# A change to a kernel

A Trainium2 kernel in raw Bass. Each change is traced through the code before it is run; then its result is given, and at the end why.

## The inputs

From the reference program:

~~~python
D_MODEL = 1024
BATCH = 1
SEQ = 1024
DEPTH = 2
MLA_HEADS = 4
MLA_Q_LORA = 256
MLA_KV_LORA = 128
MLA_NOPE = 64
MLA_ROPE = 32
MLA_V = 64
ROPE_THETA = 10000.0
LRU_WIDTH = 256
LRU_BLOCKS = 4
LRU_BLOCK_W = LRU_WIDTH // LRU_BLOCKS
CONV_WIDTH = 4
LRU_C = 8.0
SB_HEADS = 4
SB_HD = 64
HG_HEADS = 4
HG_DK = 64
HG_DV = 64
HG_CHUNK = 64
Q_BLOCK = 128
GROUP_W = MLA_HEADS * MLA_V
D_MIX = MLA_HEADS * MLA_V + LRU_WIDTH + SB_HEADS * SB_HD + HG_HEADS * HG_DV
FFN_HIDDEN = -(-8 * D_MODEL // (3 * 256)) * 256
NORM_EPS = 1e-6
MASK_VALUE = -1e30
LB_FLOOR = 1e-30
IN_WIDTHS = (MLA_Q_LORA, MLA_KV_LORA, MLA_ROPE,
             LRU_WIDTH, LRU_WIDTH,
             SB_HEADS * SB_HD, SB_HEADS * SB_HD, SB_HEADS * SB_HD,
             HG_HEADS * HG_DK, HG_HEADS * HG_DK, HG_HEADS * HG_DV, HG_HEADS * HG_DV)
D_IN = sum(IN_WIDTHS)
kernel_name = 'hybrid_parallel_mla_rglru_stickbreak_hgrn2'
~~~

The reference program's inputs, by name, type and shape:

~~~text
x: float32 [1, 1024, 1024]
positions: int32 [1, 1024]
ln1_g: float32 [2, 1024]
w_in: float32 [2, 1024, 2720]
mla_q_norm_g: float32 [2, 256]
mla_w_uq: float32 [2, 256, 384]
mla_kv_norm_g: float32 [2, 128]
mla_w_ukv: float32 [2, 128, 512]
lru_conv_w: float32 [2, 4, 256]
lru_conv_b: float32 [2, 256]
lru_w_a: float32 [2, 4, 64, 64]
lru_b_a: float32 [2, 256]
lru_w_x: float32 [2, 4, 64, 64]
lru_b_x: float32 [2, 256]
lru_lambda: float32 [2, 256]
hgrn_lb_logits: float32 [2, 256]
hgrn_norm_g: float32 [2, 256]
group_norm_g: float32 [2, 3, 256]
w_out: float32 [2, 1024, 1024]
ln2_g: float32 [2, 1024]
w_ffn_gate: float32 [2, 1024, 2816]
w_ffn_up: float32 [2, 1024, 2816]
w_ffn_down: float32 [2, 2816, 1024]
final_norm_g: float32 [1024]
~~~

## The kernel

This version passes the check below. Parts that the changes do not touch are left out, as marked.

~~~python
import math
import numpy as np
import concourse.bass as bass
from concourse import mybir
from contextlib import ExitStack
F32 = mybir.dt.float32
F32R = mybir.dt.float32r
I32 = mybir.dt.int32
U8 = mybir.dt.uint8
ACT = mybir.ActivationFunctionType
ALU = mybir.AluOpType
AX = mybir.AxisListType
P = 128
D = 1024
S = 1024
# ... lines 16 to 20 left out
Q_LORA, KV_LORA, NOPE, ROPE, HD = 256, 128, 64, 32, 64
# ... lines 22 to 24 left out
LRU_C = 8.0
# ... lines 26 to 28 left out
NCH = S // P
LEVELS = 7
D_IN = 2720
C_CQ, C_CKV, C_ROPE, C_X, C_GATE = 0, 256, 384, 416, 672
C_SBQ, C_SBK, C_SBV = 928, 1184, 1440
C_HQ, C_HF, C_HI, C_HG = 1696, 1952, 2208, 2464
MLA_SCALE = (NOPE + ROPE) ** -0.5
SB_SCALE = HD ** -0.5
LN_FLOOR = 2.0 ** -60
LN_SCALE = 1e15
# ... lines 39 to 52 stand in the diff
    with ctx:
        base = (nc.sbuf_base + 31) // 32 * 32
        cursor = [base]
        def fixed(name, shape, dtype=F32):
            size = math.prod(shape[1:]) * (1 if dtype == U8 else 4)
            t = nc.alloc_sbuf_tensor_at(name, shape, dtype, offset=cursor[0])
            cursor[0] += (size + 31) // 32 * 32
            return t
        CO = fixed("constants", [P, K_N])
# ... lines 62 to 68 stand in the diff
        WA = fixed("w_a_blocks", [P, P])
        WX = fixed("w_x_blocks", [P, P])
        RT = fixed("rope", [P, S])
        raw = [fixed(f"w_raw{i}", [P, 1024]) for i in range(2)]
        whi = [fixed(f"w_hi{i}", [P, 1024], F32R) for i in range(2)]
        wlo = [fixed(f"w_lo{i}", [P, 1024], F32R) for i in range(2)]
        NM = fixed("mla_neg_max", [P, 2, 2])
        RSUM = fixed("mla_row_sum", [P, 4, 2])
        GMS = fixed("group_mean_sq", [P, 2, TT])
        RS = fixed("rs", [P, S])
# ... lines 79 to 85 left out
        def at_r(name, kb, shape, dtype=F32):
            return nc.alloc_sbuf_tensor_at(name, shape, dtype, offset=R0 + kb * KB)
# ... lines 88 to 90 left out
        YC = at_r("y_c", 24, [P, TT, GROUP_W])
        h = at_r("h", 32, [P, KT, S])
        ps = ctx.enter_context(nc.psum_tensor("ps", [P, 8, HALF], F32))
        def pair(p, rows=slice(0, P)):
            return ps[rows, 2 * p:2 * p + 2, :]
        def wide(ap):
            return ap.rearrange("p (b n) -> p b n", b=2)
# ... lines 98 to 100 left out
        def sem(name):
            s = ctx.enter_context(nc.semaphore(name))
            names.append(s)
            return s
# ... lines 105 to 108 left out
        raw_loaded = sems("raw_loaded", 2)
        hi_split = sem("hi_split")
        slot_split = sem("slot_split")
        proj_done = sem("proj_done")
        bank_free = sems("pair_free", 4)
        small_loaded = sem("small_loaded")
# ... lines 115 to 120 left out
        dve_step = sem("dve_step")
# ... lines 122 to 124 left out
        def load_slot(sp, n, parts):
            if n >= 4:
                sp.wait_ge(slot_split, n - 3)
            for dst, src in parts:
                sp.dma_start(dst, src).then_inc(raw_loaded[n % 2], 16)
        def split_slot(pool, n, dmas, jobs, width=1024):
            i = n % 2
            pool.wait_ge(raw_loaded[i], 16 * dmas)
            if jobs:
                pool.wait_ge(proj_done, jobs)
            nc.gpsimd.tensor_tensor(whi[i][:, 0:width], raw[i][:, 0:width], ones[:, 0:1].broadcast_to([P, width]),
                                    ALU.mult).then_inc(hi_split, 1)
            pool.wait_ge(hi_split, n - 1)
            nc.gpsimd.tensor_tensor(wlo[i][:, 0:width], raw[i][:, 0:width],
                                    whi[i][:, 0:width].bitcast(F32),
                                    ALU.subtract).then_inc(slot_split, 1)
# ... lines 141 to 158 left out
        def project_slot(pe, n, job, p, before_k=None, order=None):
            if n >= 2:
                pe.wait_ge(slot_split, n - 1)
            last = product(pe, 2 * p, slot_lhs(n), u_rhs, KT, before_k, order)
            if job is not None:
                last.then_inc(proj_done, 1)
        def norm_sems(name):
            return tuple(sem(f"{name}_{part}") for part in ("sq", "acc", "hi", "lo"))
        def norm_act(act, F, m, SQ, hi, gain):
# ... lines 168 to 170 left out
            nc.scalar.activation(SQ[m % 2][:, :], h[:, m, :], ACT.Square).then_inc(sq, 1)
            nc.scalar.activation(hi, h[:, m, :], ACT.Copy, scale=gain).then_inc(hi_done, 1)
        def norm_pool(pool, F, m, SQ, ACC):
# ... lines 174 to 179 left out
            nc.gpsimd.tensor_tensor(ACC[:, :], SQ[0][:, :] if m == 1 else ACC[:, :], SQ[m % 2][:, :],
                                    ALU.add).then_inc(acc, 1)
# ... lines 182 to 192 left out
        def norm_rs(act, p, read):
            nc.scalar.activation(wide(RS[:, :]), pair(p), ACT.Ln, scale=1.0 / D,
                                 bias=eps[:, 0:1]).then_inc(read[0], 1)
            act.wait_ge(*read)
            nc.scalar.activation(RS[:, :], RS[:, :], ACT.Exp, scale=-0.5).then_inc(rstd_ready, 1)
        def ln1(m):
            return vecs[:, V_LN1 + m:V_LN1 + m + 1]
        def load_bd_slots(sp, row0):
            for n, c in enumerate((C_HF, C_HQ)):
                src = w_in[row0:row0 + D, c:c + P].rearrange("(k p) c -> p k c", p=P)
                sp.dma_start(raw[n][:, :].rearrange("p (k c) -> p k c", c=P), src).then_inc(raw_loaded[n], 16)
        XIN = [at_u(f"x_in{i}", 32 + 4 * i, [P, D]) for i in range(TT)]
        XSQ = [at_u(f"x_sq{i}", 4 * i, [P, D]) for i in range(2)]
        RD = at_r("rs_diagonal", 64, [P, TT, P])
# ... lines 207 to 212 stand in the diff
        RK = at_r("turns", 88, [64, S])
        x_loaded = sems("x_loaded", TT)
# ... lines 215 to 219 left out
        pos_done = sem("pos_done")
        norm0 = norm_sems("norm0")
# ... lines 222 to 233 stand in the diff
                    sp.dma_start(XIN[t][:, :], x[t * P:(t + 1) * P, :]).then_inc(x_loaded[t], 16)
                    if t == 1:
# ... lines 236 to 241 left out
            def _(pool):
# ... lines 243 to 245 left out
                for n in range(2):
                    split_slot(pool, n + 2, 1, 0)
            @block.vector
            def _(dve):
# ... lines 250 to 256 stand in the diff
                def step(ins):
                    nonlocal n
                    n += 1
                    ins.then_inc(lb_step, 1)
                    dve.wait_ge(lb_step, n)
                w = lambda i, a=0, b=2: LW[:, i, a:b]
                step(nc.vector.tensor_tensor(w(1), w(0), w(0, 2, 4), ALU.max))
                step(nc.vector.tensor_tensor(w(2), w(0), w(1), ALU.subtract))
                step(nc.vector.tensor_tensor(w(2, 2, 4), w(0, 2, 4), w(1), ALU.subtract))
# ... lines 266 to 287 left out
                def turn(ins):
                    nonlocal r
                    r += 1
                    ins.then_inc(rope_step, 1)
                    dve.wait_ge(rope_step, r)
                dve.wait_ge(pos_done, 1)
                turn(nc.vector.tensor_scalar(wide(AN[:, :]), pair(2, slice(0, 64)), CO[0:64, K_FREQ:K_FREQ + 1],
                                             None, ALU.mult))
                turn(nc.vector.tensor_scalar(RK[:, :], AN[:, :], 1.0 / (2 * math.pi), ROUND, ALU.mult, ALU.add))
                turn(nc.vector.tensor_scalar(RK[:, :], RK[:, :], ROUND, None, ALU.subtract))
# ... lines 298 to 303 stand in the diff
                    ident.rearrange("p (o c) -> p o c", o=1).broadcast_to([P, TT, P]), ALU.mult).then_inc(rs_diag, 1)
# ... lines 305 to 307 left out
                turn(nc.vector.tensor_scalar(RT[32:64, :], RT[32:64, :], CO[32:64, K_SIGN:K_SIGN + 1], None,
# ... lines 309 to 314 stand in the diff
                act.wait_ge(lb_step, 15)
                nc.scalar.activation(LW[:, 7:10, :], LW[:, 7:10, :], ACT.Ln).then_inc(ready0, 1)
                for t in range(TT):
# ... lines 318 to 320 left out
                    nc.scalar.activation(XSQ[t % 2][:, :], XIN[t][:, :], ACT.Square,
                                         accum_out=XMS[:, t:t + 1]).then_inc(x_sq, 1)
                    act.wait_ge(proj_done, t + 1)
                    nc.scalar.activation(
                        h[:, :, t * P:(t + 1) * P],
                        pair(t % 2).rearrange("p b (k t) -> p (b k) t", t=P), ACT.Copy).then_inc(h_written, 1)
                act.wait_ge(x_sq, TT)
                nc.scalar.activation(XMS[:, :], XMS[:, :], ACT.Ln, scale=1.0 / D, bias=eps[:, 0:1]).then_inc(x_rs, 1)
                act.wait_ge(x_rs, 1)
                nc.scalar.activation(XMS[:, :], XMS[:, :], ACT.Exp, scale=-0.5).then_inc(x_rs, 1)
                act.wait_ge(h_written, TT)
                for m in range(KT):
                    nc.scalar.activation(uhi[:, m, :], h[:, m, :], ACT.Copy, scale=ln1(m)).then_inc(norm0[2], 1)
                act.wait_ge(ms_done, 1)
                nc.scalar.activation(wide(RS[:, :]), pair(3), ACT.Copy).then_inc(rs_part, 1)
                act.wait_ge(rope_step, 7)
                nc.scalar.activation(RK[0:32, :], AN[0:32, :], ACT.Abs).then_inc(act_step, 1)
                act.wait_ge(act_step, 1)
                nc.scalar.activation(RT[0:32, :], RK[0:32, :], ACT.Sin, scale=-1.0,
                                     bias=half_pi[0:32, 0:1]).then_inc(ready0, 1)
# ... lines 341 to 347 stand in the diff
                    last = nc.tensor.matmul(ps[0:64, 4 + half, :], ones[0:1, 0:64],
                                            PF[0:1, half * HALF:(half + 1) * HALF], start=True, stop=True)
                last.then_inc(pos_done, 1)
                for t in range(TT):
# ... lines 352 to 358 left out
                    last.then_inc(proj_done, 1)
# ... lines 360 to 369 left out
                pe.wait_ge(slot_split, 1)
                product(pe, 0, slot_lhs(0), u_rhs, KT, before)
        end_of_block()
        bF, bT, bB, bM, bK, bCUM, bQ, bG, bV = (
# ... lines 374 to 378 left out
        EC = at_r("exp_cum", 68, [P, S])
        ST = at_r("states", 72, [P, NCH, P])
        XP = at_r("x_padded", 76, [P, S + 4])
        XC = at_r("x_conv", 81, [P, S])
        GT = at_r("gate", 85, [P, S])
        TR = at_r("rec_gate", 89, [P, S])
        TI = at_r("in_gate", 93, [P, S])
        GE = at_r("gelu", 97, [P, S])
        TH = at_r("tanh_log_a", 56, [P, S])
# ... lines 388 to 394 stand in the diff
        key_ready = sem("key_ready")
        f_soft2 = sem("f_soft2")
        logf_ready = sem("logf_ready")
        cum_ready = sem("cum_ready")
# ... lines 399 to 406 left out
        ec_ready = sem("ec_ready")
# ... lines 408 to 420 left out
        o_ready = sem("o_ready")
# ... lines 422 to 433 stand in the diff
        gelu_sq = sem("gelu_sq")
        gelu_in = sem("gelu_in")
# ... lines 436 to 438 left out
        def group_bd(l, pr):
            slots = [C_HF, C_HQ, C_HG, C_HI, C_X, C_GATE]
            def chunks(t, n=P):
                return t[:, :].rearrange("p (c t) -> p c t", t=n)
            def col(i):
                return pv[:, i:i + 1]
            with nc.Block() as block:
                @block.sync
                def _(sp):
# ... lines 448 to 452 left out
                    for n, (of_pair, of_latent) in ((6, (C_HF + P, C_CQ)), (7, (C_HQ + P, C_CQ + P))):
                        src = w_in[bass.ds(l * D, D), bass.ds(pr * (of_latent - of_pair) + of_pair, P)]
                        load_slot(sp, n, [(raw[n % 2][:, :].rearrange("p (k c) -> p k c", c=P),
                                           src.rearrange("(k p) c -> p k c", p=P))])
                    for W, src in ((WA, w_a), (WX, w_x)):
                        for j in range(2):
                            at = slice(64 * j, 64 * j + 64)
                            sp.dma_start(W[at, at], src[bass.ds((l * 4 + pr * 2 + j) * 64, 64), :])\
                                .then_inc(gate_loaded, 16)
                @block.gpsimd
                def _(pool):
# ... lines 464 to 476 stand in the diff
                        if chunk == 0:
# ... lines 478 to 502 left out
                    pe.wait_ge(bank_free[1], 2)
# ... lines 504 to 510 stand in the diff
                                                   bV[:, c * P:(c + 1) * P], ident)
                    last.then_inc(vT_done, 1)
                    pe.wait_ge(gate_loaded, 64)
                    pe.wait_ge(conv_step, 4)
# ... lines 515 to 538 left out
                    pe.wait_ge(gates_read, 2)
# ... lines 540 to 562 left out
                            last.then_inc(oms_done, 1)
                    pe.wait_ge(od_ready, 1)
# ... lines 565 to 581 stand in the diff
                    nc.scalar.activation(bT[:, :], bT[:, :], ACT.Exp, scale=-1.0).then_inc(f_soft2, 1)
                    act.wait_ge(f_soft2, 2)
# ... lines 584 to 622 stand in the diff
                    nc.scalar.activation(wide(bF[:, :]), pair(1), ACT.Ln, scale=1.0 / HD, bias=eps[:, 0:1])\
                        .then_inc(orstd, 1)
# ... lines 625 to 657 stand in the diff
                    nc.vector.scalar_tensor_tensor(bB[:, :], bF[:, :], 0.0, bT[:, :], ALU.min, ALU.subtract)\
# ... lines 659 to 667 stand in the diff
                    for c in range(NCH):
                        at = slice(c * P, (c + 1) * P)
                        nc.vector.tensor_tensor_scan(bCUM[:, at], ones[:, :], bM[:, at], 0.0, ALU.mult, ALU.add)\
                            .then_inc(cum_ready, 1)
                    dve.wait_ge(cum_ready, NCH)
                    def level_in(L):
                        n = 64 >> L
                        cum = bCUM[:, :].rearrange("p (b s n) -> p b s n", s=2, n=n)
# ... lines 676 to 681 left out
                        nc.vector.tensor_tensor(e[:, :, 0, :], mid, cum[:, :, 0, :], ALU.subtract).then_inc(e_in, 1)
                        nc.vector.tensor_tensor(e[:, :, 1, :], cum[:, :, 1, :], mid, ALU.subtract).then_inc(e_in, 1)
# ... lines 684 to 709 left out
                    def conv():
                        dve.wait_ge(proj_done, 4)
# ... lines 712 to 715 left out
                        nc.vector.tensor_scalar(XC[:, :], XP[:, 0:S], col(V_TAP), col(V_CB), ALU.mult, ALU.add)\
                            .then_inc(conv_step, 1)
                        for k in range(1, CONV):
                            dve.wait_ge(conv_step, k)
                            nc.vector.scalar_tensor_tensor(XC[:, :], XP[:, k:k + S], col(V_TAP + k), XC[:, :],
                                                           ALU.mult, ALU.add).then_inc(conv_step, 1)
                    level_in(0)
                    level_in(1)
# ... lines 724 to 742 stand in the diff
                    nc.vector.tensor_tensor(bQ[:, :], bQ[:, :], bK[:, :], ALU.mult).then_inc(qk_ready, 1)
                    dve.wait_ge(kdec_ready, 1)
                    dve.wait_ge(level_done, LEVELS)
                    nc.vector.tensor_tensor(bB[:, :], bK[:, :], bF[:, :], ALU.mult).then_inc(ke_ready, 1)
                    level_scores(LEVELS - 1)
# ... lines 748 to 761 stand in the diff
                    for c in range(NCH):
                        if c >= 1:
                            dve.wait_ge(st_ready, 2 * c)
                        for j in range(2):
                            r = slice(64 * j, 64 * j + 64)
                            upd = ps[r, 4 + c // 4, (c % 4) * P + 64 * j:(c % 4) * P + 64 * j + 64]
                            if c == 0:
                                ins = nc.vector.tensor_copy(ST[r, 0, r], upd)
                            else:
                                ins = nc.vector.scalar_tensor_tensor(ST[r, c, r], ST[r, c - 1, r],
                                                                     EC[r, (c + 1) * P - 1:(c + 1) * P], upd,
                                                                     ALU.mult, ALU.add)
                            ins.then_inc(st_ready, 1)
                    dve.wait_ge(diag_done, 1)
                    nc.vector.tensor_tensor(wide(bV[:, :]), pair(0), wide(bV[:, :]), ALU.mult).then_inc(od_ready, 1)
                    dve.wait_ge(od_ready, 1)
                    dve.wait_ge(o_done, 1)
# ... lines 779 to 803 stand in the diff
        SBK = at_r("sb_k", 40, [P, PAIRS, S])
# ... lines 805 to 814 left out
        RTMP = at_r("rope_tmp", 24, [P, S])
# ... lines 816 to 835 left out
        def latents(l):
# ... lines 837 to 852 left out
            with nc.Block() as block:
# ... lines 854 to 888 left out
                def _(pe):
                    for j, name in enumerate(LAT_JOBS):
# ... lines 891 to 897 left out
                        elif name in ("sum_q", "sum_kv"):
# ... lines 899 to 905 left out
                            last.then_inc(proj_done, 1)
                        elif name[:2] == "vT":
# ... lines 908 to 913 left out
                            last.then_inc(proj_done, 1)
                        else:
                            kind, pr = name[:2], int(name[-1])
                            n = SLOT[f"mla{pr}"]
                            pe.wait_ge(slot_split, n - 1)
# ... lines 919 to 925 left out
                            last.then_inc(proj_done, 1)
                @block.scalar
                def _(act):
                    def read(name, to):
                        j = JOB[name]
                        act.wait_ge(proj_done, j)
                        return nc.scalar.activation(to, pair(j % 4), ACT.Copy)
                    def done(name, ins):
                        ins.then_inc(bank_free[JOB[name] % 4], 1)
                    exp_and_ln()
                    def square(name, k, t):
                        act.wait_ge(bank_free[JOB[name] % 4], JOB[name] // 4 + 1)
                        nc.scalar.activation(LSQ[k][:, :], t, ACT.Square).then_inc(lat_sq, 1)
                    def latent_rs(name, width):
                        p, n = JOB[name] % 4, JOB[name] // 4 + 1
                        act.wait_ge(proj_done, JOB[name])
# ... lines 942 to 944 left out
                        nc.scalar.activation(LRS[:, :], LRS[:, :], ACT.Exp, scale=-0.5).then_inc(lat_rs, 1)
# ... lines 946 to 949 left out
                    for k in range(2):
                        act.wait_ge(lat_t, k + 1)
                        nc.scalar.activation(CQH[:, k, :], CQ[:, k, :], ACT.Copy).then_inc(lat_hi, 1)
                    latent_rs("sum_kv", KV_LORA)
                    act.wait_ge(lat_t, 3)
                    nc.scalar.activation(CKH[:, :], CKV[:, :], ACT.Copy).then_inc(lat_hi, 1)
                    done("vT_s0", read("vT_s0", SBV[:, 0, :, :].rearrange("p (b c) t -> p b (c t)", b=2)))
                    for pr in range(PAIRS):
                        for name, to in ((f"qn{pr}", QH), (f"kn{pr}", KH)):
                            j = JOB[name]
                            act.wait_ge(proj_done, j)
# ... lines 961 to 975 left out
                def _(dve):
                    def read(name, to):
# ... lines 978 to 1016 left out
                    for pr in range(PAIRS):
                        j = JOB[f"qp{pr}"]
                        dve.wait_ge(proj_done, j)
                        for i in range(2):
# ... lines 1021 to 1026 left out
                            ins = nc.vector.tensor_tensor(wide(RTMP[64:96, :]),
# ... lines 1028 to 1086 left out
        def group_ac(pr):
            with nc.Block() as block:
# ... lines 1089 to 1146 left out
                def _(dve):
# ... lines 1148 to 1154 left out
                    for s in range(JOBS + 4):
                        if s >= 3:
                            dve.wait_ge(pv_done, s - 2)
                            if s - 3 < JOBS:
# ... lines 1159 to 1161 left out
                                ins = nc.vector.tensor_scalar(
                                    YA[:, tile_of(i), bass.ds(pr * P + (i % 2) * HD, HD)], ps[:, 3, 0:HD],
                                    RSUM[:, i % 4, 1:2], None, ALU.mult)
                            if s >= 4:
# ... lines 1166 to 1168 left out
                                ins = nc.vector.tensor_copy(YC[:, tile_of(i), bass.ds(pr * P + (i % 2) * HD, HD)],
# ... lines 1170 to 1325 left out
        def output_ffn(l):
# ... lines 1327 to 1403 left out
            with nc.Block() as block:
# ... lines 1405 to 1526 left out
                def _(act):
# ... lines 1528 to 1548 left out
                    nc.scalar.activation(BRS[:, :], BRS[:, :], ACT.Exp, scale=-0.5).then_inc(b_rstd, 1)
                    for j, _, g, half, tile in AC_TILES:
                        gain = vecs[:, V_GN + 4 * g + half:V_GN + 4 * g + half + 1]
                        act.wait_ge(proj_done, j + 1)
                        nc.scalar.activation(wide(uhi[:, tile, :]), pair(j % 4), ACT.Copy, scale=gain)\
                            .then_inc(mix_hi, 1)
                    for t in range(PAIRS):
                        act.wait_ge(b_t, t + 1)
                        nc.scalar.activation(uhi[:, 2 + t, :], BT[t][:, :], ACT.Copy).then_inc(mix_hi, 1)
# ... lines 1558 to 1561 left out
                    act.wait_ge(proj_done, J_NORM + 1)
# ... lines 1563 to 1576 left out
                def _(dve):
                    nc.vector.tensor_tensor(GSQ[:, TT:, :], YC[:, :, :], YC[:, :, :], ALU.mult).then_inc(c_sq, 1)
                    dve.wait_ge(c_sq, 1)
                    nc.vector.tensor_reduce(GMS[:, 1, :], GSQ[:, TT:, :], AX.X, ALU.add).then_inc(c_sq, 1)
# ... lines 1581 to 1590 left out
                    for n, (j, _, g, half, tile) in enumerate(AC_TILES):
                        gain = vecs[:, V_GN + 4 * g + half:V_GN + 4 * g + half + 1]
                        dve.wait_ge(mix_hi, PAIRS + n + 1)
                        nc.vector.scalar_tensor_tensor(wide(ulo[:, tile, :]), pair(j % 4), gain,
                                                       wide(uhi[:, tile, :].bitcast(F32)),
                                                       ALU.mult, ALU.subtract).then_inc(bank_free[j % 4], 1)
                    for t in range(PAIRS):
                        dve.wait_ge(mix_hi, PAIRS + 4 + t + 1)
                        nc.vector.tensor_tensor(ulo[:, 2 + t, :], BT[t][:, :], uhi[:, 2 + t, :].bitcast(F32),
                                                ALU.subtract).then_inc(mix_lo, 1)
                    dve.wait_ge(h_loaded, 16 * KT)
                    for m in range(KT):
                        j = J_OUT + m
                        dve.wait_ge(proj_done, j + 1)
# ... lines 1605 to 1625 left out
        def final():
            with nc.Block() as block:
# ... lines 1628 to 1636 left out
                def _(pe):
                    for k in range(KT):
# ... lines 1639 to 1644 left out
                        last.then_inc(proj_done, 1)
                @block.scalar
                def _(act):
                    for k in range(KT):
                        act.wait_ge(proj_done, k + 1)
# ... lines 1650 to 1653 left out
                def _(dve):
                    for k in range(KT):
                        if k >= 3:
                            dve.wait_ge(proj_done, k - 2)
# ... lines 1658 to 1683 left out
    for L in range(LEVELS):
# ... lines 1685 to 1693 left out
        for pr in range(PAIRS):
# ... lines 1695 to 1699 left out
def kernel(x, positions, ln1_g, w_in, mla_q_norm_g, mla_w_uq, mla_kv_norm_g, mla_w_ukv,
           lru_conv_w, lru_conv_b, lru_w_a, lru_b_a, lru_w_x, lru_b_x, lru_lambda,
           hgrn_lb_logits, hgrn_norm_g, group_norm_g, w_out, ln2_g,
# ... lines 1703 to 1705 left out
    arrays = dict(
        x=x.reshape(S, D), positions=positions.reshape(1, S),
        vec_table=vector_table(ln1_g, ln2_g, mla_q_norm_g, mla_kv_norm_g, group_norm_g, lru_conv_w, lru_conv_b,
                               lru_b_a, lru_b_x, lru_lambda, hgrn_norm_g, final_norm_g),
# ... lines 1710 to 1716 stand in the diff
    nc = bacc.Bacc("TRN2", target_bir_lowering=False, num_devices=1)
    ap = {name: nc.dram_tensor(name, a.shape, mybir.dt.from_np(a.dtype), kind="ExternalInput").ap()
          for name, a in arrays.items()}
    out = nc.dram_tensor("out", (S, D), F32, kind="ExternalOutput").ap()
    build(nc, out=out, **ap)
    r = run_bass_kernel_spmd(nc, [arrays], core_ids=[0])
    return r.results[0]["out"].reshape(1, S, D)
~~~

## The check

Each version is built for the chip and then run in the instruction-level simulator with its race detector on. The run must end, and the outputs must be finite and agree with the reference within bounds. A version can fail by a data race, a semaphore race, a deadlock, NaN or inf, wrong values, a read of memory that it has not written, or a refusal by the build. The simulator fills memory that was never written with NaN and refuses most reads of bytes that still belong to an earlier tile.

## Change 1, to the kernel above

~~~diff
--- before.py
+++ after.py
@@ -39,14 +39,14 @@
 PAIR_ROWS = 9
 V_TAP, V_CB, V_BA, V_BX, V_LAM, V_HG = 0, 4, 5, 6, 7, 8
 V_LN1, V_LN2, V_QN, V_KVN, V_GN, V_ROWS = 18, 26, 34, 36, 37, 43
-W_LBA, W_LBC, W_LBD, W_C1, W_T0, W_T1, W_T2, W_T3, W_T4, W_N = 9, 10, 11, 12, 13, 14, 15, 16, 17, 18
+W_LBA, W_LBC, W_LBD, W_C1, W_N = 9, 10, 11, 12, 13
 K_ID, K_NEGS, K_NEGC, K_HEADS, K_FREQ, K_SIGN, K_N = 0, 128, 256, 384, 512, 513, 514
 TWO_PI_1 = 6.28125
 TWO_PI_2 = float(np.float32(np.round((2 * math.pi - 6.28125) * 2 ** 20) / 2 ** 20))
 TWO_PI_3 = float(np.float32(2 * math.pi - 6.28125 - TWO_PI_2))
 ROUND = 1.5 * 2.0 ** 23
 PI_BELOW = 3.1415925
-def build(nc, x, positions, vec_table, w_in, w_uq, w_ukv, w_a, w_x, lb_logits, w_out,
+def build(nc, x, positions, vec_table, w_in, w_uq, w_ukv, w_a, w_x, lb_logits, lam, w_out,
           w_gate, w_up, w_down, consts, level_masks, out):
     h_dram = nc.dram_tensor("h_spill", (D, S), F32).ap()
     ctx = ExitStack()
@@ -62,7 +62,7 @@
         LM = fixed("level_mask", [P, LEVELS * 64], U8)
         ones = fixed("ones", [P, P])
         vecs = fixed("vectors", [P, V_ROWS])
-        lbt = fixed("lower_bound", [P, 3, 4])
+        lbt = fixed("lower_bound", [P, 4, 4])
         pv = fixed("pair_vectors", [P, W_N])
         eps = fixed("eps", [P, 1])
         half_pi = fixed("half_pi", [P, 1])
@@ -207,6 +207,7 @@
         XMS = at_r("x_mean_sq", 72, [P, TT])
         LMI = at_r("level_mask_int", 92, [P, LEVELS * 64], I32)
         LW = at_r("lb_work", 73, [P, 12, 4])
+        LV = at_r("lam_work", 74, [P, 6, 4])
         PI_ = at_r("pos_int", 76, [1, S], I32)
         PF = at_r("pos_float", 80, [1, S])
         AN = at_r("angle", 84, [64, S])
@@ -222,12 +223,15 @@
         ready0 = sem("ready0")
         rope_step = sem("rope_step")
         lb_step = sem("lb_step")
+        lam_soft = sem("lam_soft")
+        lam_step = sem("lam_step")
         with nc.Block() as block:
             @block.sync
             def _(sp):
                 sp.dma_start(CO[:, :], consts[:, :]).then_inc(small_loaded, 16)
                 sp.dma_start(LMI[:, :], level_masks[:, :]).then_inc(small_loaded, 16)
                 sp.dma_start(LW[:, 0, :], lb_logits[:, :]).then_inc(small_loaded, 16)
+                sp.dma_start(LV[:, 0, :], lam[:, :]).then_inc(small_loaded, 16)
                 sp.dma_start(PI_[:, :], positions[:, :]).then_inc(small_loaded, 16)
                 sp.dma_start(vecs[:, :], vec_table[0:P, :]).then_inc(small_loaded, 16)
                 for t in range(TT):
@@ -250,7 +254,7 @@
                 nc.vector.memset(ones[:, :], 1.0).then_inc(ready0, 1)
                 nc.vector.memset(eps[:, :], EPS).then_inc(ready0, 1)
                 nc.vector.memset(half_pi[:, :], math.pi / 2).then_inc(ready0, 1)
-                dve.wait_ge(small_loaded, 80)
+                dve.wait_ge(small_loaded, 96)
                 nc.vector.tensor_copy(LM[:, :], LMI[:, :]).then_inc(dve_step, 1)
                 nc.vector.tensor_copy(PF[:, :], PI_[:, :]).then_inc(pos_ready, 1)
                 n = 0
@@ -298,6 +302,26 @@
                 for part in (TWO_PI_1, TWO_PI_2, TWO_PI_3):
                     turn(nc.vector.scalar_tensor_tensor(AN[:, :], RK[:, :], -part, AN[:, :], ALU.mult, ALU.add))
                 turn(nc.vector.tensor_scalar(AN[:, :], AN[:, :], PI_BELOW, -PI_BELOW, ALU.min, ALU.max))
+                c = 0
+                def lam_next(ins):
+                    nonlocal c
+                    c += 1
+                    ins.then_inc(lam_step, 1)
+                    dve.wait_ge(lam_step, c)
+                v = lambda i: LV[:, i, :]
+                dve.wait_ge(lam_soft, 2)
+                lam_next(nc.vector.tensor_scalar(v(5), v(0), -1.0, 0.0, ALU.mult, ALU.max))
+                lam_next(nc.vector.tensor_scalar(v(2), v(1), 2.0, None, ALU.add))
+                lam_next(nc.vector.reciprocal(v(2), v(2)))
+                lam_next(nc.vector.tensor_tensor(v(2), v(2), v(1), ALU.mult))
+                lam_next(nc.vector.tensor_tensor(v(3), v(2), v(2), ALU.mult))
+                lam_next(nc.vector.tensor_scalar(v(4), v(3), 1.0 / 17, 1.0 / 15, ALU.mult, ALU.add))
+                for term in (13, 11, 9, 7, 5, 3, 1):
+                    lam_next(nc.vector.tensor_tensor(v(4), v(4), v(3), ALU.mult))
+                    lam_next(nc.vector.tensor_scalar(v(4), v(4), 1.0 / term, None, ALU.add))
+                lam_next(nc.vector.tensor_tensor(v(4), v(4), v(2), ALU.mult))
+                lam_next(nc.vector.scalar_tensor_tensor(v(4), v(4), 2.0, v(5), ALU.mult, ALU.add))
+                lam_next(nc.vector.tensor_scalar(lbt[:, 3, :], v(4), -LRU_C, None, ALU.mult))
                 dve.wait_ge(x_rs, 2)
                 nc.vector.tensor_tensor(
                     RD[:, :, :], XMS[:, :].rearrange("p (t o) -> p t o", o=1).broadcast_to([P, TT, P]),
@@ -309,6 +333,10 @@
                                              ALU.mult))
             @block.scalar
             def _(act):
+                act.wait_ge(small_loaded, 96)
+                nc.scalar.activation(LV[:, 1, :], LV[:, 0, :], ACT.Abs).then_inc(lam_soft, 1)
+                act.wait_ge(lam_soft, 1)
+                nc.scalar.activation(LV[:, 1, :], LV[:, 1, :], ACT.Exp, scale=-1.0).then_inc(lam_soft, 1)
                 act.wait_ge(lb_step, 3)
                 nc.scalar.activation(LW[:, 3, :], LW[:, 2, :], ACT.Exp).then_inc(ready0, 1)
                 act.wait_ge(ready0, 5)
@@ -341,7 +369,7 @@
                 nc.scalar.activation(RT[32:64, :], AN[32:64, :], ACT.Sin).then_inc(ready0, 1)
             @block.tensor
             def _(pe):
-                pe.wait_ge(small_loaded, 80)
+                pe.wait_ge(small_loaded, 96)
                 pe.wait_ge(ready0, 3)
                 pe.wait_ge(pos_ready, 1)
                 for half in range(2):
@@ -388,7 +416,6 @@
         LE = [bF, bT]
         KL = [bB, bM]
         pair_vecs = sem("pair_vecs")
-        lam_part = sem("lam_part")
         f_soft = sem("f_soft")
         b_ready = sem("b_ready")
         kx_ready = sem("kx_ready")
@@ -422,12 +449,10 @@
         osq_ready = sem("osq_ready")
         oms_done = sem("oms_done")
         orstd = sem("orstd")
-        gelu_part = sem("gelu_part")
-        pool_scaled = sem("pool_scaled")
         conv_step = sem("conv_step")
         gates_done = sem("gates_done")
         gates_read = sem("gates_read")
-        la_ready = sem("la_ready")
+        decay_sq = sem("decay_sq")
         decay_ready = sem("decay_ready")
         neg_ready = sem("neg_ready")
         root_ready = sem("root_ready")
@@ -464,13 +489,6 @@
                     nc.gpsimd.memset(SC[:, :, :, :], 0.0).then_inc(sc_zero, 1)
                     nc.gpsimd.memset(ST[:, :, :], 0.0).then_inc(st_zero, 1)
                     nc.gpsimd.memset(XP[:, 0:3], 0.0).then_inc(st_zero, 1)
-                    for n in range(2, len(slots) + 2):
-                        split_slot(pool, n, n // 2, n - 2)
-                        if n in (4, 5, 7):
-                            t, (read, count) = {4: (bG, (bank_free[0], 2)), 5: (bV, (bank_free[1], 2)),
-                                                7: (GT, (bank_free[1], 3))}[n]
-                            pool.wait_ge(read, count)
-                            nc.gpsimd.tensor_tensor(t[:, :], t[:, :], RS[:, :], ALU.mult).then_inc(pool_scaled, 1)
                 @block.tensor
                 def _(pe):
                     def level(L, chunk):
@@ -504,7 +522,7 @@
                     project_slot(pe, 5, 5, 1, two_levels(3))
                     for c in range(NCH):
                         level(5, c)
-                    pe.wait_ge(pool_scaled, 2)
+                    pe.wait_ge(bank_free[1], 2)
                     pe.wait_ge(sc_ready, 10)
                     for c in range(NCH):
                         last = nc.tensor.transpose(ps[:, 4 + c // 4, (c % 4) * P:(c % 4 + 1) * P],
@@ -565,17 +583,25 @@
                     project_slot(pe, len(slots), None, 0, head_sums)
                 @block.scalar
                 def _(act):
+                    def slot_hi(n):
+                        i = n % 2
+                        act.wait_ge(raw_loaded[i], 16 * (n // 2))
+                        if n > 2:
+                            act.wait_ge(proj_done, n - 2)
+                        nc.scalar.activation(whi[i][:, :], raw[i][:, :], ACT.Copy).then_inc(hi_split, 1)
                     exp_and_ln()
+                    nc.scalar.activation(pv[:, 0:PAIR_ROWS], vecs[:, bass.ds(pr * PAIR_ROWS, PAIR_ROWS)], ACT.Copy)\
+                        .then_inc(pair_vecs, 1)
+                    nc.scalar.activation(pv[:, W_LBA:W_LBA + 4].rearrange("p (i o) -> p i o", o=1),
+                                         lbt[:, :, bass.ds(l * 2 + pr, 1)], ACT.Copy).then_inc(pair_vecs, 1)
                     act.wait_ge(pair_vecs, 2)
-                    nc.scalar.activation(col(W_T0), col(V_LAM), ACT.Abs).then_inc(lam_part, 1)
-                    act.wait_ge(lam_part, 1)
-                    nc.scalar.activation(col(W_T0), col(W_T0), ACT.Exp, scale=-1.0).then_inc(lam_part, 1)
                     act.wait_ge(bank_free[0], 1)
                     nc.scalar.activation(bT[:, :], bF[:, :], ACT.Abs).then_inc(f_soft, 1)
                     act.wait_ge(f_soft, 1)
                     nc.scalar.activation(bT[:, :], bT[:, :], ACT.Exp, scale=-1.0).then_inc(f_soft, 1)
                     act.wait_ge(f_soft, 2)
                     nc.scalar.activation(bT[:, :], bT[:, :], ACT.Ln, bias=1.0).then_inc(f_soft, 1)
+                    slot_hi(2)
                     act.wait_ge(b_ready, 1)
                     nc.scalar.activation(bT[:, :], bB[:, :], ACT.Abs, bias=col(W_LBD)).then_inc(f_soft2, 1)
                     act.wait_ge(f_soft2, 1)
@@ -584,39 +610,41 @@
                     nc.scalar.activation(bT[:, :], bT[:, :], ACT.Ln, bias=1.0).then_inc(f_soft2, 1)
                     act.wait_ge(kx_ready, 1)
                     nc.scalar.activation(bK[:, :], bF[:, :], ACT.Exp, bias=col(W_LBC)).then_inc(key_ready, 1)
-                    act.wait_ge(cum_ready, NCH)
-                    nc.scalar.activation(EC[:, :], bCUM[:, :], ACT.Exp).then_inc(ec_ready, 1)
+                    slot_hi(3)
                     for L in range(LEVELS):
                         act.wait_ge(e_in, 2 * (L + 1))
                         nc.scalar.activation(LE[L % 2][:, :], LE[L % 2][:, :], ACT.Exp).then_inc(e_ready, 1)
-                        if L == 1:
-                            act.wait_ge(proj_done, 2)
-                            nc.scalar.activation(wide(bG[:, :]), pair(0), ACT.Copy).then_inc(bank_free[0], 1)
-                        if L == 3:
-                            act.wait_ge(proj_done, 3)
-                            nc.scalar.activation(wide(bV[:, :]), pair(1), ACT.Copy).then_inc(bank_free[1], 1)
+                        if L == 0:
+                            act.wait_ge(cum_ready, NCH)
+                            nc.scalar.activation(EC[:, :], bCUM[:, :], ACT.Exp).then_inc(ec_ready, 1)
+                        if L in (1, 3, 5):
+                            slot_hi({1: 4, 3: 5, 5: 6}[L])
                     act.wait_ge(vT_done, 1)
                     nc.scalar.activation(VTOK[:, :, :].rearrange("p (b c) t -> p b (c t)", b=2), pair(2),
                                          ACT.Copy).then_inc(vtok_ready, 1)
-                    act.wait_ge(proj_done, 5)
-                    nc.scalar.activation(wide(GT[:, :]), pair(1), ACT.Copy).then_inc(bank_free[1], 1)
                     act.wait_ge(kx2_ready, 1)
                     nc.scalar.activation(bF[:, :], bF[:, :], ACT.Exp).then_inc(kdec_ready, 1)
                     act.wait_ge(gates_done, 1)
                     nc.scalar.activation(wide(TR[:, :]), pair(0), ACT.Sigmoid, bias=col(V_BA)).then_inc(gates_read, 1)
                     nc.scalar.activation(wide(TI[:, :]), pair(1), ACT.Sigmoid, bias=col(V_BX)).then_inc(gates_read, 1)
-                    act.wait_ge(pool_scaled, 3)
+                    act.wait_ge(bank_free[1], 3)
                     nc.scalar.activation(GE[:, :], GT[:, :], ACT.Square).then_inc(gelu_sq, 1)
+                    act.wait_ge(bank_free[0], 3)
+                    act.wait_ge(conv_step, 4)
                     nc.scalar.activation(XP[:, 0:S], bG[:, :], ACT.Sigmoid).then_inc(silu_th, 1)
                     act.wait_ge(gelu_in, 1)
-                    nc.scalar.activation(GE[:, :], GE[:, :], ACT.Sigmoid, scale=2 * math.sqrt(2 / math.pi))\
+                    nc.scalar.activation(GE[:, :], GE[:, :], ACT.Sigmoid, scale=2 * math.sqrt(2 / math.pi) * 0.044715)\
                         .then_inc(gelu_th, 1)
-                    act.wait_ge(la_ready, 1)
+                    act.wait_ge(gates_read, 2)
                     act.wait_ge(level_done, LEVELS)
-                    nc.scalar.activation(TH[:, :], TR[:, :], ACT.Tanh).then_inc(decay_ready, 1)
+                    nc.scalar.activation(TH[:, :], TR[:, :], ACT.Tanh, scale=col(W_C1)).then_inc(decay_ready, 1)
                     exp_and_ln()
                     act.wait_ge(dve_step, 1)
-                    nc.scalar.activation(XP[:, 0:S], TR[:, :], ACT.Exp).then_inc(decay_ready, 1)
+                    nc.scalar.activation(XP[:, 0:S], TR[:, :], ACT.Exp, scale=col(W_C1)).then_inc(decay_ready, 1)
+                    act.wait_ge(decay_ready, 2)
+                    act.wait_ge(dve_step, 2)
+                    nc.scalar.activation(XC[:, :], XP[:, 0:S], ACT.Square).then_inc(decay_sq, 1)
+                    slot_hi(7)
                     act.wait_ge(o_ready, 1)
                     nc.scalar.activation(bQ[:, :], bCUM[:, :], ACT.Square).then_inc(osq_ready, 1)
                     act.wait_ge(oms_done, 1)
@@ -625,33 +653,16 @@
                     act.wait_ge(orstd, 1)
                     nc.scalar.activation(bF[:, :], bF[:, :], ACT.Exp, scale=-0.5).then_inc(orstd, 1)
                     act.wait_ge(neg_ready, 1)
+                    nc.scalar.activation(TH[:, :], TH[:, :], ACT.Relu, scale=-1.0).then_inc(root_ready, 1)
+                    act.wait_ge(root_ready, 1)
                     nc.scalar.activation(TH[:, :], TH[:, :], ACT.Sqrt).then_inc(root_ready, 1)
                 @block.vector
                 def _(dve):
-                    nc.vector.tensor_copy(pv[:, 0:PAIR_ROWS], vecs[:, bass.ds(pr * PAIR_ROWS, PAIR_ROWS)])\
-                        .then_inc(pair_vecs, 1)
-                    nc.vector.tensor_copy(pv[:, W_LBA:W_LBA + 3].rearrange("p (i o) -> p i o", o=1),
-                                          lbt[:, :, bass.ds(l * 2 + pr, 1)]).then_inc(pair_vecs, 1)
-                    dve.wait_ge(pair_vecs, 2)
-                    n = 2
-                    def step(ins):
-                        nonlocal n
-                        n += 1
-                        ins.then_inc(pair_vecs, 1)
-                        dve.wait_ge(pair_vecs, n)
-                    nc_ts = nc.vector.tensor_scalar
-                    step(nc_ts(col(W_T1), col(V_LAM), -1.0, 0.0, ALU.mult, ALU.max))
-                    dve.wait_ge(lam_part, 2)
-                    step(nc_ts(col(W_T2), col(W_T0), 2.0, None, ALU.add))
-                    step(nc.vector.reciprocal(col(W_T2), col(W_T2)))
-                    step(nc.vector.tensor_tensor(col(W_T2), col(W_T2), col(W_T0), ALU.mult))
-                    step(nc.vector.tensor_tensor(col(W_T3), col(W_T2), col(W_T2), ALU.mult))
-                    step(nc_ts(col(W_T4), col(W_T3), 1.0 / 17, 1.0 / 15, ALU.mult, ALU.add))
-                    for term in (13, 11, 9, 7, 5, 3, 1):
-                        step(nc_ts(col(W_T4), col(W_T4), col(W_T3), 1.0 / term, ALU.mult, ALU.add))
-                    step(nc.vector.tensor_tensor(col(W_T4), col(W_T4), col(W_T2), ALU.mult))
-                    step(nc.vector.scalar_tensor_tensor(col(W_T4), col(W_T4), 2.0, col(W_T1), ALU.mult, ALU.add))
-                    step(nc_ts(col(W_C1), col(W_T4), -LRU_C, None, ALU.mult))
+                    def slot_lo(n):
+                        i = n % 2
+                        dve.wait_ge(hi_split, n - 1)
+                        nc.vector.tensor_tensor(wlo[i][:, :], raw[i][:, :], whi[i][:, :].bitcast(F32),
+                                                ALU.subtract).then_inc(slot_split, 1)
                     nc.vector.tensor_tensor(wide(bF[:, :]), pair(0), wide(RS[:, :]), ALU.mult).then_inc(bank_free[0], 1)
                     dve.wait_ge(bank_free[0], 1)
                     dve.wait_ge(f_soft, 3)
@@ -659,9 +670,11 @@
                         .then_inc(b_ready, 1)
                     dve.wait_ge(b_ready, 1)
                     nc.vector.tensor_tensor(bF[:, :], bB[:, :], bF[:, :], ALU.subtract).then_inc(kx_ready, 1)
+                    dve.wait_ge(pair_vecs, 2)
                     nc.vector.tensor_scalar(bM[:, :], bB[:, :], col(W_LBC), col(W_LBA), ALU.add, ALU.max)\
                         .then_inc(logf_ready, 1)
                     dve.wait_ge(logf_ready, 1)
+                    slot_lo(2)
                     dve.wait_ge(f_soft2, 3)
                     nc.vector.tensor_tensor(bM[:, :], bM[:, :], bT[:, :], ALU.add).then_inc(logf_ready, 1)
                     dve.wait_ge(logf_ready, 2)
@@ -724,19 +737,35 @@
                     dve.wait_ge(proj_done, 1)
                     nc.vector.tensor_tensor(wide(bQ[:, :]), pair(1), wide(RS[:, :]), ALU.mult)\
                         .then_inc(bank_free[1], 1)
+                    slot_lo(3)
                     for L in range(LEVELS):
                         level_keys(L)
                         if L >= 1:
                             level_scores(L - 1)
                         if L + 2 < LEVELS:
                             level_in(L + 2)
+                        if L == 1:
+                            dve.wait_ge(proj_done, 2)
+                            nc.vector.tensor_tensor(wide(bG[:, :]), pair(0), wide(RS[:, :]), ALU.mult)\
+                                .then_inc(bank_free[0], 1)
+                            slot_lo(4)
+                        if L == 3:
+                            dve.wait_ge(proj_done, 3)
+                            nc.vector.tensor_tensor(wide(bV[:, :]), pair(1), wide(RS[:, :]), ALU.mult)\
+                                .then_inc(bank_free[1], 1)
+                            slot_lo(5)
                         if L == 4:
                             conv()
+                        if L == 5:
+                            slot_lo(6)
                     cum = chunks(bCUM)
                     dve.wait_ge(e_ready, LEVELS)
                     dve.wait_ge(ql_ready, 2 * LEVELS)
                     nc.vector.tensor_tensor(chunks(bF), cum[:, :, P - 1:P].broadcast_to([P, NCH, P]), cum,
                                             ALU.subtract).then_inc(kx2_ready, 1)
+                    dve.wait_ge(proj_done, 5)
+                    nc.vector.tensor_tensor(wide(GT[:, :]), pair(1), wide(RS[:, :]), ALU.mult)\
+                        .then_inc(bank_free[1], 1)
                     dve.wait_ge(ec_ready, 1)
                     nc.vector.tensor_tensor(bT[:, :], bQ[:, :], EC[:, :], ALU.mult).then_inc(qe_ready, 1)
                     dve.wait_ge(qe_ready, 1)
@@ -748,14 +777,11 @@
                     dve.wait_ge(keT_done, 1)
                     nc.vector.tensor_copy(wide(bM[:, :]), pair(3)).then_inc(ket_ready, 1)
                     dve.wait_ge(gelu_sq, 1)
-                    nc.vector.tensor_scalar(GE[:, :], GE[:, :], 0.044715, 1.0, ALU.mult, ALU.add)\
-                        .then_inc(gelu_part, 1)
-                    dve.wait_ge(gelu_part, 1)
-                    nc.vector.tensor_tensor(GE[:, :], GE[:, :], GT[:, :], ALU.mult).then_inc(gelu_in, 1)
+                    nc.vector.scalar_tensor_tensor(GE[:, :], GE[:, :], 1.0 / 0.044715, GT[:, :], ALU.add, ALU.mult)\
+                        .then_inc(gelu_in, 1)
                     dve.wait_ge(silu_th, 1)
                     nc.vector.tensor_tensor(bG[:, :], XP[:, 0:S], bG[:, :], ALU.mult).then_inc(dve_step, 1)
                     dve.wait_ge(gates_read, 2)
-                    nc.vector.tensor_scalar(TR[:, :], TR[:, :], col(W_C1), None, ALU.mult).then_inc(la_ready, 1)
                     nc.vector.tensor_tensor(TI[:, :], TI[:, :], XC[:, :], ALU.mult).then_inc(dve_step, 1)
                     dve.wait_ge(upd_done, 1)
                     dve.wait_ge(st_zero, 1)
@@ -779,25 +805,22 @@
                     nc.vector.tensor_tensor(wide(bCUM[:, :]), pair(3), wide(bV[:, :]), ALU.add).then_inc(o_ready, 1)
                     dve.wait_ge(gelu_th, 1)
                     nc.vector.tensor_tensor(GE[:, :], GE[:, :], GT[:, :], ALU.mult).then_inc(dve_step, 1)
-                    dve.wait_ge(decay_ready, 2)
-                    nc.vector.tensor_tensor(bK[:, :], XP[:, 0:S], XP[:, 0:S], ALU.mult).then_inc(dve_step, 1)
-                    dve.wait_ge(dve_step, 4)
-                    nc.vector.scalar_tensor_tensor(bK[:, :], bK[:, :], 1.0, TH[:, :], ALU.add, ALU.mult)\
-                        .then_inc(dve_step, 1)
-                    dve.wait_ge(dve_step, 5)
-                    nc.vector.tensor_scalar(TH[:, :], bK[:, :], -1.0, 0.0, ALU.mult, ALU.max).then_inc(neg_ready, 1)
+                    dve.wait_ge(decay_sq, 1)
+                    nc.vector.scalar_tensor_tensor(TH[:, :], XC[:, :], 1.0, TH[:, :], ALU.add, ALU.mult)\
+                        .then_inc(neg_ready, 1)
                     dve.wait_ge(orstd, 2)
                     nc.vector.scalar_tensor_tensor(bCUM[:, :], bCUM[:, :], col(V_HG), bF[:, :], ALU.mult, ALU.mult)\
                         .then_inc(dve_step, 1)
-                    dve.wait_ge(dve_step, 6)
+                    dve.wait_ge(dve_step, 4)
                     nc.vector.tensor_tensor(YD[:, bass.ds(pr, 1), :].rearrange("p o s -> p (o s)"),
                                             bCUM[:, :], bG[:, :], ALU.mult).then_inc(dve_step, 1)
-                    dve.wait_ge(root_ready, 1)
+                    slot_lo(7)
+                    dve.wait_ge(root_ready, 2)
                     nc.vector.tensor_tensor(TI[:, :], TI[:, :], TH[:, :], ALU.mult).then_inc(dve_step, 1)
-                    dve.wait_ge(dve_step, 8)
+                    dve.wait_ge(dve_step, 6)
                     nc.vector.tensor_tensor_scan(bB[:, :], XP[:, 0:S], TI[:, :], 0.0, ALU.mult, ALU.add)\
                         .then_inc(dve_step, 1)
-                    dve.wait_ge(dve_step, 9)
+                    dve.wait_ge(dve_step, 7)
                     nc.vector.tensor_tensor(YB[:, bass.ds(pr, 1), :].rearrange("p o s -> p (o s)"),
                                             bB[:, :], GE[:, :], ALU.mult).then_inc(dve_step, 1)
         SBQ = at_r("sb_q", 32, [P, PAIRS, S])
@@ -1710,7 +1733,7 @@
         w_in=w_in.reshape(-1, D_IN), w_uq=mla_w_uq.reshape(-1, mla_w_uq.shape[-1]),
         w_ukv=mla_w_ukv.reshape(-1, mla_w_ukv.shape[-1]),
         w_a=lru_w_a.reshape(-1, 64), w_x=lru_w_x.reshape(-1, 64),
-        lb_logits=hgrn_lb_logits.reshape(-1, P).T, w_out=w_out.reshape(-1, D),
+        lb_logits=hgrn_lb_logits.reshape(-1, P).T, lam=lru_lambda.reshape(-1, P).T, w_out=w_out.reshape(-1, D),
         w_gate=w_ffn_gate.reshape(-1, FFN), w_up=w_ffn_up.reshape(-1, FFN), w_down=w_ffn_down.reshape(-1, D))
     arrays["consts"], arrays["level_masks"] = constants()
     arrays = {name: np.ascontiguousarray(a) for name, a in arrays.items()}
~~~

### Trace

1. Hunks in order.
 - W_C1 stays 12, the scratch columns go, and `build` gains `lam`.
 - `lbt` becomes [P,4,4]; `LV` [P,6,4] sits at R0+74 KB.
 - One more small DMA moves three waits from 80 to 96.
 - The lambda softplus moves to block 0 under `lam_soft` and `lam_step`, ending in `lbt[:, 3, :]`.
 - Pool slot splits 2 to 7 become `slot_hi` (scalar) and `slot_lo` (vector).
 - bG, bV and GT are scaled out of PSUM by the vector engine; `pool_scaled` goes.
 - The `pv` copies move to scalar, and EC moves behind level 0.
 - GELU is refactored, and the decay takes W_C1 as activation scale.
 - a² goes to XC, negate/clamp becomes Relu, and the `dve_step` counts shrink.

2. Space. `lbt` goes from 48 to 64 bytes, both padded to 64. `pv` goes from 72 bytes (96 padded) to 52 (64 padded). The fixed area shrinks by 32 bytes. LW takes 192 bytes from 73 KB, LV 96 bytes from 74 KB, PI_ starts at 76 KB. No printed buffer of block 0 overlaps.

3. Small DMAs: CO, LMI, LW, LV, PI_ and vecs are six, 6·16 = 96. The vector, tensor and new scalar waits all use 96. Pool lines 243 to 245 are left out, so a stale 80 there cannot be checked.

4. Lambda arithmetic. `lru_lambda.reshape(-1, P).T` is [128,4], column l·2+pr, the index used to read `lbt`. v1 = exp(-|lam|); v5 = max(-lam,0); v2 = v1/(2+v1); v3 = v2². v4 starts v3/17+1/15, then seven multiply-and-add pairs, then ·v2, then 2·v4+v5. This is the old series split in two instructions. Each step waits for its own count, so same-engine reads are fresh. The scalar side waits `lam_soft` 1 before Exp, and the vector engine waits 2. `rope_step` still reaches 7 before this section. `nonlocal c` finds `c = 0` in the same function.

5. `pv` copies: `pv[:, 9:13]` takes four values, the fourth being W_C1 = 12. Scalar waits `pair_vecs` 2 before its first bias, and the vector engine waits 2 before `col(W_LBC)`. Its earlier instructions on bF and bB use no column.

6. Slot counts. `slot_hi(2)` waits `raw_loaded[0]` 16 and no job; slot 0's product was in the previous block. `slot_hi(3)` waits 16 and proj_done 1; slot 4 waits 32 and 2; slot 7 waits 48 and 5. The old calls `split_slot(pool, n, n // 2, n - 2)` give the same numbers. `slot_lo(n)` waits hi_split n-1; hi_split is raised only by scalar here, slot_split only by vector. Overwriting wlo[n%2] needs the PE product n-2 finished: scalar waited for proj_done n-2 before the hi_split increment, so that order carries over. Reloading raw for slot 4 waits slot_split 1, reached after both reads of raw[0]. Scalar Copy into F32R and vector subtract into F32R are forms already used for uhi and ulo.

7. Could the split now stuck in the vector stream deadlock with the levels? Before the loop the vector engine does slot_lo(2), needing `slot_hi(2)`, which scalar issues before waiting on b_ready. slot_lo(3) needs proj_done 1, from the slot 1 product, already split. At L=1, level_scores(0) precedes slot_lo(4); the PE needs only slot_split 2 to run slot 3. Then proj_done 2 and `slot_hi(4)` follow scalar's exp(1). At L=3, level_scores(2) needs the slot 4 product with its levels, which need slot_split 3, given at L=1. slot_lo(5) gives 4, freeing slot 5 with `two_levels(3)`; level_scores(3) is first asked for at L=4. At L=4 conv needs proj_done 4. At L=5 `slot_hi(6)` needs proj_done 4 and load 6, which waits slot_split 3. The placement of levels in slots 3 and 4 is left out, though `two_levels(3)` at slot 5 fits levels 1 and 2 at slot 4. No cycle shows.

8. Gate loads follow load 7 on the sync queue, which waits slot_split 4, given at L=3. The PE asks for gate_loaded only after level 5, so this also moves forward.

9. PSUM reads. bG reads pair 0 after proj_done 2 and raises bank_free[0] to 2; bV reads pair 1 after 3, raising bank_free[1] to 2; GT after 5, raising it to 3. The PE's bV transposes wait bank_free[1] 2, now raised by the instruction that writes scaled bV. GT waits for nothing from gates, so scalar's gates_done wait is not circular. Conv's increment to bank_free[0] 3 is in lines left out; GPSIMD scaling did not raise it, so the count is otherwise unchanged.

10. EC after exp(0) waits cum_ready 8, and the vector engine still waits ec_ready before use. The exp(0) operand is bF, separate from EC at 68 KB.

11. XP. The sigmoid overwrites it after conv_step 4, when all taps have read it, and bG is ready since bank_free[0] 3 follows 2. Exp overwrites after dve_step 1, the silu read. XC is overwritten by Square: PE gate reads ended at gates_done, and the `TI·XC` read is dve_step 2, which is waited. Square reads XP after decay_ready 2.

12. Does dropping la_ready expose TH at 56 KB? Formerly its own wait was on the vector engine's la_ready; now its own waits are scalar's gates_read 2 and level_done 7, behind the gelu_in 1 wait earlier in scalar's stream. The b buffers and level operands have left-out addresses. bQ cannot be this buffer, since bQ gets Square(bCUM) while TH lives. The retained level_done wait suggests level operands, whose PE reads it covers; the address stays unprinted. TR is now never written by vector, so both scalar reads see the sigmoid.

13. Values. (GT²+1/0.044715)·GT·0.044715 equals GT+0.044715·GT³, matching the scale. (a²+1)·tanh(log a) equals a²-1; Relu with -1 gives 1-a² clamped, then Sqrt. root_ready 2 is waited. The PSUM-free operands and [P,1] scales are legal.

14. `dve_step`: bG 1, TI 2, GE 3, bCUM 4, YD 5, TI 6, scan 7. Waits 4, 6 and 7 match the producers. The vector read of TH waits decay_sq, raised after scalar saw decay_ready 2, so Tanh has landed. ACT needs o_ready only after `slot_hi(7)`, whose inputs do not depend on the vector tail; slot_lo(7) then has hi_split 6.

15. Weighing. No printed line breaks. The riskiest access is scalar's Square into XC, closed by `act.wait_ge(dve_step, 2)` with gates_done; the leftover risk is the unprinted addresses of the buffers that may share TH's bytes, and the left-out PE waits. The forecast is a pass.

Verdict before the run: it passes the check (chance of passing: 82 in 100).

### Result

The version passed the check. It also gave the right result on a Trainium2 chip.

## Why change 1 passed

A near version deadlocked:

~~~text
DeadlockException: Deadlock detected!
simulate(): machine quiescent with 6 timeline(s) still parked — deadlock:
  Core 0: PL waits for SP, SP waits for PL.
  The program has branches, so an instruction said to be still to come may never run.
  Core 0: PL is stuck at I-1548 (EventSemaphore, just after kernel.py:491): barrier_Pool_Activation_PE_DVE_SP_gather (Sem96) is 0 and must be >= 4. SP I-1545 (Drain, just after kernel.py:485) would add 1, but comes 11 instructions after I-6749, where SP is stuck; 35 more instructions would add to it.
[cut]
~~~

From that version to this one:

~~~diff
--- before.py
+++ after.py
@@ -618,6 +618,6 @@
                             act.wait_ge(cum_ready, NCH)
                             nc.scalar.activation(EC[:, :], bCUM[:, :], ACT.Exp).then_inc(ec_ready, 1)
-                        if L in (2, 4, 5):
-                            slot_hi({2: 4, 4: 5, 5: 6}[L])
+                        if L in (1, 3, 5):
+                            slot_hi({1: 4, 3: 5, 5: 6}[L])
                     act.wait_ge(vT_done, 1)
                     nc.scalar.activation(VTOK[:, :, :].rearrange("p (b c) t -> p b (c t)", b=2), pair(2),
@@ -643,4 +643,5 @@
                     nc.scalar.activation(XP[:, 0:S], TR[:, :], ACT.Exp, scale=col(W_C1)).then_inc(decay_ready, 1)
                     act.wait_ge(decay_ready, 2)
+                    act.wait_ge(dve_step, 2)
                     nc.scalar.activation(XC[:, :], XP[:, 0:S], ACT.Square).then_inc(decay_sq, 1)
                     slot_hi(7)
@@ -748,5 +749,4 @@
                             nc.vector.tensor_tensor(wide(bG[:, :]), pair(0), wide(RS[:, :]), ALU.mult)\
                                 .then_inc(bank_free[0], 1)
-                        if L == 2:
                             slot_lo(4)
                         if L == 3:
@@ -754,6 +754,6 @@
                             nc.vector.tensor_tensor(wide(bV[:, :]), pair(1), wide(RS[:, :]), ALU.mult)\
                                 .then_inc(bank_free[1], 1)
+                            slot_lo(5)
                         if L == 4:
-                            slot_lo(5)
                             conv()
                         if L == 5:
~~~

The easiest place to break is the loop where the vector engine both consumes level results and supplies split weights. `project_slot` makes the PE wait `slot_split` n-1 before product n, and the levels run inside that product. Slot 5 therefore waits for 4, which only `slot_lo(5)` gives, and the PE call is `project_slot(pe, 5, 5, 1, two_levels(3))`.

Here `slot_lo(5)` stands at L = 3, after `level_scores(2)` and before `level_scores(3)` at L = 4. `slot_lo(4)` stands at L = 1, before `level_scores(1)` at L = 2.

The near version put `slot_lo(5)` at L = 4, behind `level_scores(3)`. The vector engine would then wait for level 3 (the wait inside `level_scores` is in lines left out), whose product waits for the split still queued behind it. `slot_lo(4)` moved the same way, behind `level_scores(1)`. If level 1 runs in slot 4, as `two_levels(3)` in slot 5 suggests, that cycle closes first; the PE lines are left out.

The message names Pool held at the end-of-block gather semaphore and SP held at I-6749. Its printed part does not name the vector and PE pair. The repair also adds `act.wait_ge(dve_step, 2)` before the Square into XC; an added wait cannot end a deadlock, so the moved splits are what ended it. SP likely waits in `load_slot` for `slot_split` 3 (load 6) or 4 (load 7). The deciding rule comes from the code: each engine's stream is in order, so a signal placed behind a wait that needs it never comes.

The trace in hindsight. The forecast was right. Step 7 decided it: it followed `slot_lo(4)` at L=1 and `slot_lo(5)` at L=3 against `level_scores(2)` and `level_scores(3)`; of these the near version broke the order of `slot_lo(5)` before `level_scores(3)`. Step 1 is false in "moves three waits from 80 to 96": two waits moved, vector and tensor, and the scalar wait on 96 is new. The level placement in slots 3 and 4 (step 7), the conv increment (step 9), the Pool lines (step 3) and the addresses of the buffers that may share TH's bytes (step 12) rested on left-out lines or a guess. The pass settles that no deadlock or reported race comes from them in the simulated run. Step 15 ranked the XC overwrite as riskiest; the near version did lack that `dve_step` wait, but its deadlock comes from the split order of step 7.

To carry over. When a producer's work is moved into the in-order stream of an engine that also waits on the consumer, place each signal before the first wait that needs the result of the work it releases, and check this per loop trip.
